# A change to a kernel

A Trainium2 kernel in raw Bass. Each change is traced through the code before it is run; then its result is given, and at the end why.

## The inputs

From the reference program:

~~~python
D_MODEL = 2048
BATCH = 1
SEQ = 256
DEPTH = 1
CHUNK = 64
MEM_LEN = 256
Q_BLOCK = 128
TOKEN_BLOCK = 128
EPS = 1e-6
ROPE_THETA = 10000.0
A_WIDTH = D_MODEL // 2
A_HEADS = 8
A_HEAD_DIM = A_WIDTH // A_HEADS
IDX_HEADS = 16
IDX_DIM = 64
TOP_K_MAX = 256
POOL_WIDTH = D_MODEL // 4
POOL_WINDOWS = (2, 4, 8, 16)
POOL_GROUP = POOL_WIDTH // 4
M_WIDTH = D_MODEL // 4
M_HEADS = 4
M_HEAD_DIM = M_WIDTH // M_HEADS
IN_SPLITS = (A_WIDTH, A_WIDTH, A_WIDTH, IDX_HEADS * IDX_DIM, IDX_DIM, IDX_HEADS, POOL_WIDTH, M_WIDTH)
IN_WIDTH = 3 * A_WIDTH + IDX_HEADS * IDX_DIM + IDX_DIM + IDX_HEADS + POOL_WIDTH + M_WIDTH
MIX_WIDTH = A_WIDTH + POOL_WIDTH + M_WIDTH
PEER_HEADS = 8
N_KEYS = 128
N_EXPERTS = N_KEYS * N_KEYS
PEER_TOPK = 16
PEER_KEY_DIM = 256
kernel_name = 'hybrid_dsa_pool_mem_peer_block'
_drawn_inputs = setup_inputs
def setup_inputs(seed: int = 0) -> dict:
    key = jax.random.key(seed)
    ks = jax.random.split(key, 20)
    f32 = jnp.float32
    def nrm(k, shape, scale):
        return jax.random.normal(k, shape, f32) * scale
    def gain(k, shape):
        return 1.0 + 0.02 * jax.random.normal(k, shape, f32)
    L = DEPTH
    return {
        'x': jax.random.normal(ks[0], (BATCH, SEQ, D_MODEL), f32),
        'mem': jax.random.normal(ks[1], (BATCH, MEM_LEN, D_MODEL), f32),
        'attn_norm_gain': gain(ks[2], (L, D_MODEL)),
        'w_in': nrm(ks[3], (L, D_MODEL, IN_WIDTH), D_MODEL ** -0.5),
        'q_norm_gain': gain(ks[4], (L, A_HEAD_DIM)),
        'k_norm_gain': gain(ks[5], (L, A_HEAD_DIM)),
        'pool_w': nrm(ks[6], (L, len(POOL_WINDOWS), POOL_GROUP, POOL_GROUP), POOL_GROUP ** -0.5),
        'pool_scale': gain(ks[7], (L, POOL_WIDTH)),
        'mem_norm_gain': gain(ks[8], (L, D_MODEL)),
        'w_mem_kv': nrm(ks[9], (L, D_MODEL, 2 * M_WIDTH), D_MODEL ** -0.5),
        'mq_norm_gain': gain(ks[10], (L, M_HEAD_DIM)),
        'mk_norm_gain': gain(ks[11], (L, M_HEAD_DIM)),
        'w_out': nrm(ks[12], (L, MIX_WIDTH, D_MODEL), MIX_WIDTH ** -0.5),
        'ffn_norm_gain': gain(ks[13], (L, D_MODEL)),
        'peer_w_q': nrm(ks[14], (L, D_MODEL, PEER_HEADS * PEER_KEY_DIM), D_MODEL ** -0.5),
        'peer_sub_keys_1': nrm(ks[15], (L, N_KEYS, PEER_KEY_DIM // 2), (PEER_KEY_DIM // 2) ** -0.5),
        'peer_sub_keys_2': nrm(ks[16], (L, N_KEYS, PEER_KEY_DIM // 2), (PEER_KEY_DIM // 2) ** -0.5),
        'peer_u': nrm(ks[17], (L, N_EXPERTS, D_MODEL), D_MODEL ** -0.5),
        'peer_v': nrm(ks[18], (L, N_EXPERTS, D_MODEL), 0.5),
    }
def setup_inputs(seed=0):
    import zlib
    import numpy as np
    out = dict(_drawn_inputs(seed))
    spreads = {}
    factors = {'q_norm_gain': 14.053,
     'k_norm_gain': 11.666,
     'mem_norm_gain': 6.411,
     'mq_norm_gain': 6.713,
     'mk_norm_gain': 7.367,
     'pool_scale': 8.0,
     'ffn_norm_gain': 5.012}
    for name, (base, spread) in spreads.items():
        noise = np.random.default_rng([zlib.crc32(name.encode()), seed]).standard_normal(out[name].shape)
        drawn = base * np.exp(spread * noise) if base else spread * noise
        out[name] = jnp.asarray(drawn.astype(out[name].dtype))
    for name, factor in factors.items():
        out[name] = (out[name] * factor).astype(out[name].dtype)
    return out
~~~

## The kernel

This version passes the check below. Parts that the changes do not touch are left out, as marked.

~~~python
from contextlib import ExitStack
import concourse.bass as bass
from concourse import mybir
import numpy as np
F32 = mybir.dt.float32
F32R = mybir.dt.float32r
U32 = mybir.dt.uint32
ALU = mybir.AluOpType
ACT = mybir.ActivationFunctionType
AX_X = mybir.AxisListType.X
P = 128
D = 2048
S = 256
TB = S // P
KT = D // P
EPS = 1e-6
A_HEADS, M_HEADS, IDX_HEADS = 8, 4, 16
UNIT = 2048
C = 512
CHUNKS = [("km", 0, 0, C), ("vm", 0, 512, C),
          ("qm", 1, 4688, C), ("qi", 1, 3072, C), ("qi", 1, 3584, C), ("ki", 1, 4096, 80), ("q", 1, 0, C),
          ("k", 1, 1024, C), ("q", 1, 512, C), ("k", 1, 1536, C), ("v", 1, 2048, C), ("v", 1, 2560, C),
          ("pu", 1, 4176, C)]
NC = len(CHUNKS)
UNITS_OF = [4 if ch[3] == C else 1 for ch in CHUNKS]
FIRST_OF = [sum(UNITS_OF[:c]) for c in range(NC + 1)]
CHUNK_OF = [c for c in range(NC) for _ in range(UNITS_OF[c])]
N_X = FIRST_OF[2]
N_KI = FIRST_OF[5]
N_OUT = FIRST_OF[-1]
N_WQ = N_OUT + 16
N_EXP = N_WQ + 16
QTR = 32
QUARTERS = P // QTR
N_ALL = N_EXP + 2 * QUARTERS * QTR
NORMED = [c for c in range(NC) if CHUNKS[c][0] in ("q", "k", "qm", "km")]
EVAC_AT = {FIRST_OF[c + 1] + (CHUNKS[c][0] == "ki"): c for c in range(NC)}
TR_CHUNKS = [c for c in range(NC) if CHUNKS[c][0] in ("qi", "ki", "q", "k", "qm", "km")]
TR_STEPS = sorted((FIRST_OF[c + 1] + 2 + part, c, part) for c in TR_CHUNKS for part in range(2)
                  if not (CHUNKS[c][0] == "ki" and part == 0))
TR_AT = {slot: t for t, (slot, _, _) in enumerate(TR_STEPS)}
TR_DONE = {(c, part): t + 1 for t, (_, c, part) in enumerate(TR_STEPS)}
IDX_AT = {26 + g: g for g in range(8)}
TOP_AT = {31 + i: i // 4 for i in range(8)}
HEAD_SLOTS = [16 + i for i in range(M_HEADS)] + [39 + i for i in range(A_HEADS)]
HEADS = len(HEAD_SLOTS)
XT_HEADS = [4, 5, 6, 7, 0, 1, 2, 3, 8, 9, 10, 11]
XT_HEADS_AT = {N_OUT - 3: range(0, 2), N_OUT - 2: range(2, 4), N_OUT - 1: range(4, 8), N_OUT: range(8, 12)}
LOGIT_AT = {x: i for i, x in enumerate(HEAD_SLOTS)}
PROBT_AT = {x + 1: i for i, x in enumerate(HEAD_SLOTS)}
AV_AT = {x + 2: i for i, x in enumerate(HEAD_SLOTS)}
SQUARE_AT = {2: (0, 0), 3: (0, 1), 5: (1, 0), 6: (1, 1)}
PEER_HEADS, PEER_K = 8, 16
SLOTS = PEER_HEADS * PEER_K
GT = 8
GROUPS = S // GT
WIDE = (QUARTERS - 1) * QTR
W_PART = 1024
WIDE_BANKS = (2, 3, 5, 6)
EXP_TILE = 10
ROUTE = 15
PAIR_AT = (7, 11)
V_BANKS = (1, 2, 3, 0, 5, 6, 7, 4)
NOT_ADMISSIBLE = -1e38
TAKEN = -3e38
ATT_SCALE = 128.0 ** -0.5
IDX_SCALE = 64.0 ** -0.5
def u_first(q):
    return N_EXP + 2 * QTR * q
def v_first(q):
    return u_first(q) + QTR
def pool_share(n):
    return 1536 if N_OUT + 2 <= n < N_EXP + QTR + 2 else 1024
def build(nc, a, out):
    with ExitStack() as ctx:
        def sb(name, shape, dt=F32):
            return ctx.enter_context(nc.sbuf_tensor(name, shape, dt))
        def sem(name):
            return ctx.enter_context(nc.semaphore(name))
        resid = sb("resid", [P, TB, D])
        big = sb("big", [P, 2 * QTR * S])
        XT = sb("XT", [P, KT, 2, S], F32R)
# ... lines 83 to 102 left out
        pu_sb = big[:, 2048:3072].rearrange("p (b d) -> p b d", b=TB)
# ... lines 104 to 108 left out
        poolM = big[:, 6144:8192].rearrange("p (g b t) -> p g b t", g=4, b=TB)
# ... lines 110 to 116 left out
        pooldT = scr[:, 0:1024].rearrange("p (g t) -> p g t", g=4)
# ... lines 118 to 132 left out
        poolW = tables[:, 896:1408].rearrange("p (g e) -> p g e", g=4)
        def tile_of(i):
            return i - M_HEADS if i >= M_HEADS else A_HEADS + i
        def mixed_of(i):
            return qmT[:, i, :] if i < M_HEADS else qT[:, i - M_HEADS, :]
# ... lines 138 to 160 left out
        spill = nc.dram_tensor("weights_spill", [QUARTERS - 2, P, S * QTR], F32, kind="Internal").ap()
        bank = [ctx.enter_context(nc.psum_tensor(f"bank{i}", [P, 512], F32)) for i in range(8)]
# ... lines 163 to 166 left out
        poolm_in = sem("poolm_in")
# ... lines 168 to 175 left out
        rstd_done = sem("rstd_done")
# ... lines 177 to 180 left out
        z_evac = sem("z_evac")
# ... lines 182 to 191 left out
        poold_psum = sem("poold_psum")
        poold_evac = sem("poold_evac")
        poolw_psum = sem("poolw_psum")
# ... lines 195 to 199 left out
        probT_evac = sem("probT_evac")
# ... lines 201 to 229 left out
        def eq2_of(s, w):
            first = s * GT * QTR if w == QTR else 0
            return eq2[:, first:first + GT * w].rearrange("p (t j) -> p t j", t=GT)
        def oh2_of(s, w):
            first = s * GT * 2 * QTR if w == QTR else 0
            return oh2[:, first:first + GT * 2 * w].rearrange("p (t q n j) -> p t q n j", t=GT, n=2, j=QTR)
        def xt_before(r):
            return KT * r
        def xt_bank(r, g):
            return bank[5 + g % 3] if r == 1 else bank[4 + g % 4]
        @block.sync
        def _(sp):
            def load_unit(n, slot, src):
                if not (isinstance(n, int) and n < 2):
                    sp.wait_ge(hi_done, n - 1)
                    sp.wait_ge(lo_dve_done, n - 1)
                    sp.wait_ge(lo_pool_done, n - 1)
                sp.dma_start(raw[:, slot, 0:src.shape[-1]], src).then_inc(raw_in[slot], 16)
            def mem_part(i):
                cols = slice(i * C, (i + 1) * C)
                sp.dma_start(ms[:, :, cols], a["mem"].rearrange("(b p) d -> p b d", p=P)[:, :, cols]).then_inc(mem_in[i], 16)
# ... lines 251 to 288 left out
        def _(pool):
            def lo_pool(n, slot, share):
                pool.wait_ge(hi_done, n + 1)
                if not (isinstance(n, int) and n < 2):
                    pool.wait_ge(pe_used, n - 1)
                nc.gpsimd.tensor_tensor(lo[:, slot, 0:share], raw[:, slot, 0:share], hi[:, slot, 0:share].bitcast(F32),
                                        ALU.subtract).then_inc(lo_pool_done, 1)
            def lo_pool_range(first, end):
                with pool.Fori(0, (end - first) // 2) as i:
                    for s in range(2):
                        lo_pool(i * 2 + (first + s), (first + s) % 2, pool_share(first))
            def weigh(g_abs, t0, s, w=QTR):
                pool.wait_ge(oh2_eq, g_abs + 1)
                if w == WIDE:
                    pool.wait_ge(g_psum, g_abs)
                for k in range(w // QTR):
                    ins = nc.gpsimd.tensor_tensor(
                        oh2_of(s, w)[:, :, k, :, :],
                        eq2_of(s, w)[:, :, k * QTR:(k + 1) * QTR].unsqueeze(2).to_broadcast([P, GT, 2, QTR]),
                        gT[:, :, bass.ds(t0, GT)].rearrange("p n t -> p t n").unsqueeze(3).to_broadcast([P, GT, 2, QTR]),
                        ALU.mult)
                ins.then_inc(oh2_done, 1)
# ... lines 311 to 313 left out
            pool.wait_ge(xt_psum, 8)
            pool.dma_start(poolM, a["c_pool"]).then_inc(poolm_in, 16)
            lo_pool_range(10, N_OUT + 1)
            lo_pool(N_OUT + 1, (N_OUT + 1) % 2, pool_share(N_OUT + 1))
# ... lines 318 to 356 left out
        def _(act):
            def make_hi(n):
                act.wait_ge(raw_in[n % 2], 16 * (n // 2 + 1))
                if n >= 2:
                    act.wait_ge(pe_used, n - 1)
                nc.scalar.activation(hi[:, n % 2, :], raw[:, n % 2, :], ACT.Copy).then_inc(hi_done, 1)
            def make_hi_loop(i, n0):
                act.wait_ge(raw_in[n0 % 2], i * 16 + 16 * (n0 // 2 + 1))
                act.wait_ge(pe_used, i * 2 + (n0 - 1))
                nc.scalar.activation(hi[:, n0 % 2, :], raw[:, n0 % 2, :], ACT.Copy).then_inc(hi_done, 1)
            def load_table(function, i):
                nc.scalar.activation(table_junk[:, i:i + 1], ident[:, 0:1], function)
            def square(src, junk, b, o):
                return nc.scalar.activation(junk, src, ACT.Square, accum_out=ssq[:, b, o:o + 1])
            def row_std(r):
                act.wait_ge(var_done, r + 1)
                nc.scalar.activation(rstd[:, r, :], var, ACT.Sqrt).then_inc(std_done, 1)
            def xt_high(psum_round, xt_round, gain, tiles=range(KT)):
                for k in tiles:
                    act.wait_ge(xt_psum, 8 * psum_round + k // 2 + 1)
                    src = xt_bank(psum_round, k // 2)[:, (k % 2) * S:(k % 2 + 1) * S]
                    nc.scalar.activation(XT[:, k, 0, :], src, ACT.Copy, scale=gains[:, gain, k:k + 1]).then_inc(xt_hi, 1)
            def evac_chunk(c):
# ... lines 380 to 391 left out
                for b in range(TB):
                    src = bank[3][:, b * w:(b + 1) * w] if name == "ki" else bank[2 * (c % 2) + b][:, 0:w]
                    ins = nc.scalar.activation(dst[:, b, 0:w], src, ACT.Copy,
                                               scale=rstd[:, CHUNKS[c][1], b:b + 1])
                ins.then_inc(z_evac, 1)
            def head_std(c):
                act.wait_ge(hvar_done, NORMED.index(c) + 1)
                nc.scalar.activation(hstat[:, 2, :], hstat[:, 1, :], ACT.Sqrt).then_inc(hstd_done, 1)
            def evac_transposed(t):
                _, c, part = TR_STEPS[t]
                name, _, first, _ = CHUNKS[c]
                act.wait_ge(tr_psum, t + 1)
                if name == "ki":
                    nc.scalar.activation(kiT, bank[4][:, 0:S], ACT.Copy).then_inc(tr_evac, 1)
                    return
                dst = {"qi": qiT, "q": qT, "k": kT, "qm": qmT, "km": kmT}[name]
                at = (4 * (first // C % 2) if name in ("qi", "q", "k") else 0) + 2 * part
                nc.scalar.activation(dst[:, at:at + 2, :], bank[4][:, :].rearrange("p (h t) -> p h t", h=2), ACT.Copy)\
                    .then_inc(tr_evac, 1)
            def index_relu(g):
                act.wait_ge(idx_psum, g + 1)
                if g >= 1:
                    act.wait_ge(idx_added, g)
                for h in range(2):
                    ins = nc.scalar.activation(relu[:, h, :, :], bank[6 + h][:, :].rearrange("p (j s) -> p j s", j=2),
                                               ACT.Relu, scale=IDX_SCALE)
                ins.then_inc(idx_relu, 1)
            def exponentials(i):
                act.wait_ge(logit_masked, i + 1)
                for b in range(TB):
                    ins = nc.scalar.activation(prob[:, i % 2, b, :], prob[:, i % 2, b, :], ACT.Exp,
                                               bias=astat[:, i % 2, 0, b:b + 1], accum_out=astat[:, i % 2, 1, b:b + 1])
                ins.then_inc(prob_exp, 1)
            def evac_probT(i):
                act.wait_ge(probT_psum, i + 1)
                if i >= 2:
                    act.wait_ge(av_psum, i - 1)
                nc.scalar.activation(probT[:, i % 2, :, :], bank[7][:, :].rearrange("p (b s) -> p b s", b=TB),
                                     ACT.Copy).then_inc(probT_evac, 1)
            def evac_av(i):
                act.wait_ge(av_psum, i + 1)
                nc.scalar.activation(mixed_of(i), bank[5][:, 0:S], ACT.Copy).then_inc(av_evac, 1)
            act.wait_ge(const_in, 16)
            xt_high(0, 0, 0, range(0, 4))
            make_hi(0)
            xt_high(0, 0, 0, range(4, 8))
            for n in range(N_OUT + 1):
                make_hi(n + 1)
                if n - 1 in TR_AT:
                    evac_transposed(TR_AT[n - 1])
# ... lines 442 to 450 left out
                if n - 1 in LOGIT_AT:
                    exponentials(LOGIT_AT[n - 1])
                if n - 1 in PROBT_AT:
                    evac_probT(PROBT_AT[n - 1])
                if n - 1 in AV_AT:
                    evac_av(AV_AT[n - 1])
                if n in XT_HEADS_AT:
                    for i in XT_HEADS_AT[n]:
                        act.wait_ge(av_evac, XT_HEADS[i] + 1)
                        nc.scalar.activation(XT[:, tile_of(XT_HEADS[i]), 0, :], mixed_of(XT_HEADS[i]), ACT.Copy)\
                            .then_inc(xt_hi, 1)
                if n - 1 in [FIRST_OF[c + 1] for c in NORMED]:
                    head_std(FIRST_OF.index(n - 1) - 1)
                if n in SQUARE_AT:
                    r, b = SQUARE_AT[n]
                    for arrived in (mem_in, [x_in])[r]:
                        act.wait_ge(arrived, 16)
                    if r == 1:
                        act.wait_ge(rstd_done, 1)
                    ins = square((ms, resid)[r][:, b, :], xs[:, b, :], b, 0)
                    if b == TB - 1:
                        ins.then_inc(ssq_done, 1)
                        row_std(r)
            load_table(ACT.Sqrt, 2)
            for g in range(2):
                act.wait_ge(poold_psum, g + 1)
                nc.scalar.activation(pooldT[:, 2 * g:2 * g + 2, :], bank[6 + g][:, :].rearrange("p (g t) -> p g t", g=2),
                                     ACT.Copy).then_inc(poold_evac, 1)
            make_hi(N_OUT + 2)
            for g in range(4):
                act.wait_ge(poolw_psum, g // 2 + 1)
                nc.scalar.activation(XT[:, 12 + g, 0, :], bank[6 + g // 2][:, (g % 2) * S:(g % 2 + 1) * S],
                                     ACT.Copy, scale=pscale[:, g:g + 1]).then_inc(xt_hi, 1)
            for oc in range(4):
                for n in range(N_OUT + 4 * oc + 2 + (oc == 0), N_OUT + 4 * oc + 6):
                    make_hi(n)
                act.wait_ge(h_added, oc + 1)
                for b in range(TB):
                    ins = square(resid[:, b, oc * C:(oc + 1) * C], hs[:, b, oc * C:(oc + 1) * C], b, oc)
            ins.then_inc(ssq_done, 1)
            row_std(2)
            xt_high(2, 3, 2)
            for m in range(17):
                if m < 16:
                    make_hi(N_WQ + m + 2)
                if m >= 1:
                    act.wait_ge(key_psum, m)
                    nc.scalar.activation(keysc[:, (m - 1) % 2, :, :],
                                         bank[4 + (m - 1) % 2][:, 0:S].rearrange("p (b n) -> p b n", b=TB), ACT.Copy)\
                        .then_inc(key_evac, 1)
            def gelu(i, j0, q):
                act.wait_ge(comb_done, i * 2 + (16 + q * QTR + j0 + 1))
                nc.scalar.activation(acts[:, bass.ds(i * 2 + j0, 1), :], comb[:, (u_first(q) + j0) % 2, :].unsqueeze(1), ACT.Gelu)\
                    .then_inc(gelu_done, 1)
            def hand_on(g, t0, s):
                act.wait_ge(g_evac, g + (GROUPS + 1))
                nc.scalar.activation(gts[:, bass.ds(t0 * QTR, GT * QTR)], stage[s][:, 0, :, :].rearrange("p t j -> p (t j)"),
                                     ACT.Copy).then_inc(gts_copied, 1)
                act.dma_start(spill[:, :, bass.ds(t0 * QTR, GT * QTR)].rearrange("q p f -> p q f"),
                              stage[s][:, 1:, :, :].rearrange("p q t j -> p q (t j)")).then_inc(spilled[s], 16)
            for q in range(QUARTERS):
                n0 = u_first(q)
                if q == 0:
                    load_table(ACT.Gelu, 0)
                    for first, end in ((0, EXP_TILE), (EXP_TILE, ROUTE - 1)):
# ... lines 516 to 519 left out
                        if end == EXP_TILE:
                            act.wait_ge(pick_shift, 1)
                            nc.scalar.activation(pick, pick, ACT.Exp).then_inc(pick_exp, 1)
                            load_table(ACT.Gelu, 1)
                    make_hi(n0 + ROUTE + 1)
                    gelu(0, ROUTE - 1, 0)
                    for x, dst in enumerate((i1T, i2T)):
# ... lines 527 to 532 left out
                else:
                    with act.Fori(0, QTR // 2 - 1) as i:
                        for s in range(2):
                            make_hi_loop(i, n0 + s + 2)
                            gelu(i, s, q)
                            if q == 1:
                                hand_on(i * 2 + s, i * (2 * GT) + s * GT, s)
                    make_hi(n0 + QTR)
                    gelu(0, QTR - 2, q)
                    if q == 1:
                        hand_on(GROUPS - 2, S - 2 * GT, 0)
                        make_hi(n0 + QTR + 1)
                        gelu(0, QTR - 1, q)
                        hand_on(GROUPS - 1, S - GT, 1)
# ... lines 547 to 562 left out
        def _(dve):
            steps = [0]
            def step(ins):
                steps[0] += 1
                ins.then_inc(dve_step, 1)
            def steps_but(k):
                dve.wait_ge(dve_step, steps[0] - k)
            def link(ins):
                step(ins)
                steps_but(0)
            tt = nc.vector.tensor_tensor
            def lo_dve(n, slot, share):
                dve.wait_ge(hi_done, n + 1)
                if not (isinstance(n, int) and n < 2):
                    dve.wait_ge(pe_used, n - 1)
                tt(lo[:, slot, share:UNIT], raw[:, slot, share:UNIT], hi[:, slot, share:UNIT].bitcast(F32),
                   ALU.subtract).then_inc(lo_dve_done, 1)
            def row_rstd(r):
                dve.wait_ge(ssq_done, r + 1)
                sums = ssq[:, :, 0]
                if r == 2:
                    link(nc.vector.tensor_reduce(ssum, ssq, AX_X, ALU.add))
                    sums = ssum
                nc.vector.tensor_scalar(var, sums, 1.0 / D, EPS, ALU.mult, ALU.add).then_inc(var_done, 1)
                dve.wait_ge(std_done, r + 1)
                nc.vector.reciprocal(rstd[:, r, :], rstd[:, r, :]).then_inc(rstd_done, 1)
                dve.wait_ge(rstd_done, r + 1)
            def xt_low(xt_round, gain, tiles=range(KT)):
                for k in tiles:
                    dve.wait_ge(xt_hi, xt_before(xt_round) + (k | 1) + 1)
                    src = xt_bank(xt_round, k // 2)[:, (k % 2) * S:(k % 2 + 1) * S]
                    nc.vector.scalar_tensor_tensor(XT[:, k, 1, :], src, gains[:, gain, k:k + 1],
                                                   XT[:, k, 0, :].bitcast(F32), ALU.mult, ALU.subtract).then_inc(xt_lo, 1)
            def heads_a(c):
                z = zt[:, c % 2].rearrange("p b (h d) -> p (b h) d", d=P)
                t = tmpA.rearrange("p (h d) -> p h d", d=P)
                dve.wait_ge(z_evac, c + 1)
                link(tt(t, z, z, ALU.mult))
                link(nc.vector.tensor_reduce(hstat[:, 0, :], t, AX_X, ALU.add))
                nc.vector.tensor_scalar(hstat[:, 1, :], hstat[:, 0, :], 1.0 / P, EPS, ALU.mult, ALU.add)\
                    .then_inc(hvar_done, 1)
            def signal_ready(ins, c):
                ins.then_inc(z_ready, 1)
                dve.wait_ge(z_ready, TR_CHUNKS.index(c) + 1)
            def heads_b(c):
                name = CHUNKS[c][0]
                dve.wait_ge(z_evac, c + 1)
                z = zt[:, c % 2]
                if c in NORMED:
# ... lines 612 to 641 left out
            def index_add(g):
                b = g // 4
                dve.wait_ge(idx_relu, g + 1)
                for j in range(2):
                    for h in range(2):
                        head = 2 * (2 * (g % 4) + j) + h
                        ins = nc.vector.scalar_tensor_tensor(score[:, b, :], relu[:, h, j, :], wi[:, b, head:head + 1],
                                                             score[:, b, :], ALU.mult, ALU.add)
                        if (j, h) != (1, 1):
                            link(ins)
                ins.then_inc(idx_added, 1)
                dve.wait_ge(idx_added, g + 1)
            def take_eight(b):
                link(nc.vector.max(top8, score[:, b, :]))
                link(nc.vector.match_replace(score[:, b, :], top8, score[:, b, :], TAKEN))
            def softmax_head(i):
# ... lines 658 to 662 left out
                if i >= M_HEADS:
                    link(nc.vector.scalar_tensor_tensor(prob[:, r, :, :], src, ATT_SCALE, mbias, ALU.mult, ALU.add))
                else:
                    link(nc.vector.tensor_scalar(prob[:, r, :, :], src, ATT_SCALE, None, ALU.mult))
# ... lines 667 to 676 left out
            xt_low(0, 0, range(0, 4))
            lo_dve(0, 0, pool_share(0))
            xt_low(0, 0, range(4, 8))
            for n in range(N_OUT + 1):
                lo_dve(n + 1, (n + 1) % 2, pool_share(n + 1))
                if n < 2:
                    xt_low(0, 0, range(4 * n + 8, 4 * n + 12))
# ... lines 684 to 686 left out
                if n == N_KI + 1:
                    dve.wait_ge(pe_used, N_KI + 1)
                    nc.vector.tensor_reduce(ki_z, bank[2][0:80, :].rearrange("p (n t) -> p t n", n=2), AX_X, ALU.add)\
                        .then_inc(ki_summed, 1)
                if n in [FIRST_OF[c + 1] for c in NORMED]:
                    heads_a(FIRST_OF.index(n) - 1)
                if n - 1 in IDX_AT:
                    index_add(IDX_AT[n - 1])
                if n in TOP_AT:
                    for _ in range(2):
                        take_eight(TOP_AT[n])
                if n == max(TOP_AT) + 1:
                    for b in range(TB):
                        link(nc.vector.tensor_scalar(mbias[:, b, :], score[:, b, :], 0.5 * (TAKEN + NOT_ADMISSIBLE),
                                                     -1e30, ALU.is_gt, ALU.mult))
                if n - 1 in LOGIT_AT:
                    softmax_head(LOGIT_AT[n - 1])
                if n - 1 in [FIRST_OF[c + 1] for c in TR_CHUNKS]:
                    heads_b(FIRST_OF.index(n - 1) - 1)
                if n in XT_HEADS_AT:
                    for i in XT_HEADS_AT[n]:
                        dve.wait_ge(xt_hi, xt_before(2) + i + 1)
                        k = tile_of(XT_HEADS[i])
                        tt(XT[:, k, 1, :], mixed_of(XT_HEADS[i]), XT[:, k, 0, :].bitcast(F32), ALU.subtract)\
                            .then_inc(xt_lo, 1)
                if n in SQUARE_AT and SQUARE_AT[n][1] == TB - 1:
                    row_rstd(SQUARE_AT[n][0])
                if n == 3:
                    dve.wait_ge(mixc_in, 32)
            lo_dve(N_OUT + 2, (N_OUT + 2) % 2, pool_share(N_OUT + 2))
            for g in range(4):
                dve.wait_ge(xt_hi, xt_before(2) + HEADS + (g | 1) + 1)
                nc.vector.scalar_tensor_tensor(XT[:, 12 + g, 1, :], bank[6 + g // 2][:, (g % 2) * S:(g % 2 + 1) * S],
                                               pscale[:, g:g + 1], XT[:, 12 + g, 0, :].bitcast(F32),
                                               ALU.mult, ALU.subtract).then_inc(xt_lo, 1)
            for oc in range(4):
                for n in range(N_OUT + 4 * oc + 2 + (oc == 0), N_OUT + 4 * oc + 6):
                    lo_dve(n, n % 2, pool_share(n))
                dve.wait_ge(pe_used, N_OUT + 4 * oc + 4)
                for b in range(TB):
                    r = resid[:, b, oc * C:(oc + 1) * C]
                    ins = tt(r, r, bank[2 * (oc % 2) + b][:, :], ALU.add)
                ins.then_inc(h_added, 1)
            row_rstd(2)
            for oc in range(4):
                cols = slice(oc * C, (oc + 1) * C)
                for b in range(TB):
                    ins = nc.vector.tensor_scalar(hs[:, b, cols], resid[:, b, cols], rstd[:, 2, b:b + 1], None, ALU.mult)
                ins.then_inc(rows_scaled, 1)
            xt_low(3, 2)
            def best_eight(lists, half):
                cols, others = slice(8 * half, 8 * half + 8), len(lists) - 1
                for values, best, where in lists:
                    steps_but(others)
                    step(nc.vector.max(best[:, cols], values))
                for values, best, where in lists:
                    steps_but(others)
                    step(nc.vector.max_index(where[:, cols], best[:, cols], values))
                if half == 0:
                    for values, best, where in lists:
                        steps_but(others)
                        step(nc.vector.match_replace(values, best[:, cols], values, TAKEN))
            def add_halves(b):
                nc.vector.tensor_reduce(comb[:, b, :], bank[b][:, :].rearrange("p (n t) -> p t n", n=2), AX_X, ALU.add)\
                    .then_inc(comb_done, 1)
            def combine_query(m):
                if m >= 2:
                    dve.wait_ge(key_psum, m - 1)
                dve.wait_ge(pe_used, N_WQ + m + 1)
                add_halves((N_WQ + m) % 2)
            def combine_tile(j, q, b):
                if not (isinstance(j, int) and q == 0 and j < 2):
                    dve.wait_ge(gelu_done, j + (q * QTR - 1))
                dve.wait_ge(pe_used, j + (u_first(q) + 1))
                add_halves(b)
            def key_list(m, b):
                return keysc[:, m % 2, b, :], v16[:, b, m, :], ix16[:, b, m, :]
            def pair_list(b, h):
                step(tt(cand[:, b, :].rearrange("p (a c) -> p a c", a=16),
                        v16[:, b, 2 * h, :].unsqueeze(2).to_broadcast([P, 16, 16]),
                        v16[:, b, 2 * h + 1, :].unsqueeze(1).to_broadcast([P, 16, 16]), ALU.add))
                return cand[:, b, :], pick[:, b, h, :], ci[:, b, 16 * h:16 * h + 16]
            for m in range(17):
# ... lines 770 to 781 left out
                if m < 16:
                    lo_dve(n + 2, n % 2, pool_share(n + 2))
                if m >= 1:
                    best_eight(lists, 1)
            steps_but(0)
            def positions():
                nc.vector.tensor_copy(ixf, ix16)
                pairs = ci.rearrange("p b (h k) -> p (b h) k", h=8)
                halves = cab.rearrange("p b (h w) k -> p (b h) w k", w=2)
                nc.vector.tensor_single_scalar(halves[:, :, 0, :], pairs, 4, ALU.logical_shift_right)
                link(nc.vector.tensor_single_scalar(halves[:, :, 1, :], pairs, 15, ALU.bitwise_and))
                link(nc.vector.tensor_copy(abf, cab))
            def entries(b, first, end):
                for a in range(first, end):
                    ins = nc.vector.scalar_tensor_tensor(
                        sel[:, a, :, :], abf[:, b, :, :], float(a),
                        ixf[:, b, :, a].unsqueeze(2).to_broadcast([P, 16, 16]), ALU.is_equal, ALU.mult)
                link(ins)
            def picked(b, which):
                nc.vector.tensor_reduce(isel[:, which, b, :].rearrange("p (h k) -> p h k", h=8),
                                        sel.rearrange("p a (h w) k -> p w h k a", w=2)[:, which], AX_X, ALU.add).then_inc(slots_picked, 1)
                dve.wait_ge(slots_picked, 2 * b + which + 1)
            def take_weights(g_abs, t0, s):
                dve.wait_ge(g_psum, g_abs + 1)
                nc.vector.tensor_reduce(gts[:, bass.ds(t0 * QTR, GT * QTR)].rearrange("p (t j) -> p t j", j=QTR),
                                        bank[2 + s][:, :].rearrange("p (t n j) -> p t j n", t=GT, n=2), AX_X, ALU.add)\
                    .then_inc(g_evac, 1)
            def take_wide(g, s, uses):
                if not (isinstance(g, int) and g < 2):
                    dve.wait_ge(gts_copied, g - 1)
                    dve.wait_ge(spilled[s], uses * 16)
                dve.wait_ge(g_psum, g + (GROUPS + 1))
                for i, x in enumerate(WIDE_BANKS):
                    ins = nc.vector.tensor_reduce(
                        stage[s][:, :, 2 * i:2 * i + 2, :].rearrange("p q t j -> p t q j"),
                        bank[x][:, 0:4 * WIDE].rearrange("p (t q n j) -> p t q j n", t=2, n=2, j=QTR), AX_X, ALU.add)
                ins.then_inc(g_evac, 1)
            def one_hots(t0, s, tiles=slice(0, QTR), after=None):
                w = tiles.stop - tiles.start
                if after is not None:
                    dve.wait_ge(oh2_done, after)
                tt(eq2_of(s, w), iota[:, tiles].unsqueeze(1).to_broadcast([P, GT, w]),
                   i2T[:, bass.ds(t0, GT)].unsqueeze(2).to_broadcast([P, GT, w]), ALU.is_equal).then_inc(oh2_eq, 1)
                tt(oh1[:, s, :, :], iota.unsqueeze(1).to_broadcast([P, GT, P]),
                   i1T[:, bass.ds(t0, GT)].unsqueeze(2).to_broadcast([P, GT, P]), ALU.is_equal).then_inc(oh1_done, 1)
            def one_hots_wide(g, t0, s):
                one_hots(t0, s, slice(QTR, P), g + GROUPS)
            for j in range(ROUTE):
# ... lines 830 to 838 left out
                if j == 7:
                    link(nc.vector.tensor_copy(gsum, pick[:, :, :, 0]))
                    tt(pick, pick, gsum.unsqueeze(3).to_broadcast([P, TB, 8, 16]), ALU.subtract).then_inc(pick_shift, 1)
                    positions()
                if j == 8:
# ... lines 844 to 861 left out
            link(nc.vector.tensor_copy(gT[:, 0, :].bitcast(F32R), bank[6][:, 0:S]))
            tt(gT[:, 1, :], bank[6][:, 0:S], gT[:, 0, :], ALU.subtract).then_inc(gsplit_done, 1)
            dve.wait_ge(slots_evac, 2)
            for s in range(2):
# ... lines 866 to 883 left out
            for q in range(QUARTERS):
# ... lines 885 to 905 left out
                def last_tile():
                    n = u_first(q) + QTR - 1
                    combine_tile(QTR - 1, q, n % 2)
                    if q == 1:
                        take_wide(GROUPS - 1, 1, GROUPS // 2 - 1)
                    lo_dve(n + 2, n % 2, pool_share(n + 2))
                def weighted(j, s):
                    if not isinstance(j, int):
                        j = bass.ds(j, 1)
                        x, g = acts[:, j, :].rearrange("p o t -> p (o t)"), gts_tj[:, :, j].rearrange("p t o -> p (t o)")
                    else:
                        x, g = acts[:, j, :], gts_tj[:, :, j]
                    tt(prod[:, s, :], x, g, ALU.mult).then_inc(prod_done, 1)
                def weighted_low(count, s):
                    dve.wait_ge(ah_done, count)
                    tt(al[:, s, :], prod[:, s, :], ah[:, s, :].bitcast(F32), ALU.subtract).then_inc(al_done, 1)
                if q == 1:
                    last_tile()
# ... lines 924 to 950 left out
                for i, x in enumerate(V_BANKS):
# ... lines 952 to 955 left out
                    r = resid[:, x // 4, (x % 4) * C:(x % 4 + 1) * C]
                    tt(r, r, bank[x][:, :], ALU.add).then_inc(v_added, 1)
                if q < QUARTERS - 1:
                    lo_dve(n + 1, (n + 1) % 2, pool_share(n + 1))
        @block.tensor
        def _(pe):
            def unit_there(n):
                pe.wait_ge(hi_done, n + 1)
                pe.wait_ge(lo_dve_done, n + 1)
                pe.wait_ge(lo_pool_done, n + 1)
            def transpose_rows(src, xt_round, pairs=range(KT // 2)):
                banks = 3 if xt_round == 1 else 4
                for g in pairs:
                    if xt_round == 0 and g % 2 == 0:
                        pe.wait_ge(mem_in[g // 2], 16)
                    if g >= banks:
                        pe.wait_ge(xt_lo, xt_before(xt_round) + 2 * (g - banks) + 2)
                    for k in (2 * g, 2 * g + 1):
                        for b in range(TB):
                            ins = nc.tensor.transpose(xt_bank(xt_round, g)[:, (k % 2) * S + b * P:(k % 2) * S + (b + 1) * P],
                                                      src[:, b, k * P:(k + 1) * P], ident)
                    ins.then_inc(xt_psum, 1)
            def project(n, banks, k0, nk, w, xt_round=None):
                slot = n % 2
                unit_there(n)
                for k in range(nk):
                    if xt_round is not None:
                        pe.wait_ge(xt_lo, xt_before(xt_round) + k0 + k + 1)
                    wh, wl = hi[:, slot, k * w:(k + 1) * w], lo[:, slot, k * w:(k + 1) * w]
                    for b in range(TB):
                        xh, xl = (XT[:, k0 + k, part, b * P:(b + 1) * P] for part in range(2))
                        first, last = k0 + k == 0, k0 + k == KT - 1
                        o = bank[banks + b][:, 0:w]
                        nc.tensor.matmul(o, xh, wh, start=first, stop=False)
                        nc.tensor.matmul(o, xh, wl, start=False, stop=False)
                        ins = nc.tensor.matmul(o, xl, wh, start=False, stop=last)
                ins.then_inc(pe_used, 1)
            def project_ki(slot):
                unit_there(N_KI)
                for k in range(KT):
                    wh, wl = hi[:, slot, 80 * k:80 * k + 80], lo[:, slot, 80 * k:80 * k + 80]
                    nc.tensor.matmul(bank[2][0:80, :], wh, XT[:, k, :, :].rearrange("p n t -> p (n t)"),
                                     start=(k == 0), stop=False, skip_group_check=True)
                    ins = nc.tensor.matmul(bank[2][0:80, 0:S], wl, XT[:, k, 0, :], start=False, stop=(k == KT - 1),
                                           skip_group_check=True)
                ins.then_inc(pe_used, 1)
            def transpose_ki():
                pe.wait_ge(ki_summed, 1)
                for b in range(TB):
                    ins = nc.tensor.transpose(bank[3][:, 80 * b:80 * b + 80], ki_z[:, b * P:(b + 1) * P], ident[0:80, 0:80])
                ins.then_inc(ki_psum, 1)
# ... lines 1007 to 1020 left out
            def index_scores(g):
                b, pairs = g // 4, (2 * (g % 4), 2 * (g % 4) + 1)
                if g >= 1:
                    pe.wait_ge(idx_relu, g)
                pe.wait_ge(tr_evac, TR_DONE[5, 1])
                for j, pair in enumerate(pairs):
                    for h in range(2):
                        rows = slice(64 * h, 64 * h + 64)
                        ins = nc.tensor.matmul(bank[6 + h][:, j * S:(j + 1) * S], qiT[rows, pair, b * P:(b + 1) * P],
                                               kiT[rows, :], start=True, stop=True)
                ins.then_inc(idx_psum, 1)
            def logits(i):
# ... lines 1033 to 1042 left out
                for b in range(TB):
                    ins = nc.tensor.matmul(bank[6][:, b * S:(b + 1) * S], ql[:, b * P:(b + 1) * P], kl,
                                           start=True, stop=True)
                ins.then_inc(logit_psum, 1)
            def transpose_probs(i):
                pe.wait_ge(prob_ready, i + 1)
                if i >= 1:
                    pe.wait_ge(probT_evac, i)
                for k in range(TB):
                    for b in range(TB):
                        ins = nc.tensor.transpose(bank[7][:, k * S + b * P:k * S + (b + 1) * P],
                                                  prob[:, i % 2, b, k * P:(k + 1) * P], ident)
                ins.then_inc(probT_psum, 1)
            def times_v(i):
                pe.wait_ge(probT_evac, i + 1)
                if i >= 1:
                    pe.wait_ge(av_evac, i)
                h = i - M_HEADS
                pe.wait_ge(z_evac, 2 if i < M_HEADS else 11 if h < 4 else 12)
                for k in range(TB):
                    vv = vm_sb[:, k, i * P:(i + 1) * P] if h < 0 else v_sb[:, k, h * P:(h + 1) * P]
                    ins = nc.tensor.matmul(bank[5][:, 0:S], vv, probT[:, i % 2, k, :], start=(k == 0), stop=(k == TB - 1))
                ins.then_inc(av_psum, 1)
            pe.wait_ge(const_in, 16)
            transpose_rows(ms, 0, range(0, 4))
            for n in range(N_OUT):
                c = CHUNK_OF[n]
                if n == FIRST_OF[c] and c >= 2:
                    pe.wait_ge(z_evac, c - 1)
                u, nk = n - FIRST_OF[c], KT // UNITS_OF[c]
                if n == N_KI:
                    project_ki(n % 2)
                else:
                    project(n, 2 * (c % 2), u * nk, nk, C, 0 if c == 0 else 1 if c == 2 else None)
                if n == N_KI + 1:
                    transpose_ki()
                if n < 2:
                    transpose_rows(ms, 0, range(2 * n + 4, 2 * n + 6))
                if n == N_X - 4:
                    pe.wait_ge(x_in, 16)
                    pe.wait_ge(xt_lo, xt_before(1))
                if N_X - 4 <= n < N_X:
                    g = 2 * (n - N_X + 4)
                    transpose_rows(resid, 1, range(g, g + 2))
                if n in TR_AT:
                    transpose_heads(TR_AT[n])
                if n in IDX_AT:
                    index_scores(IDX_AT[n])
                if n in LOGIT_AT:
                    logits(LOGIT_AT[n])
                if n in PROBT_AT:
                    transpose_probs(PROBT_AT[n])
                if n in AV_AT:
                    times_v(AV_AT[n])
            pe.wait_ge(poolm_in, 16)
            pe.wait_ge(z_evac, NC)
            pe.wait_ge(probT_evac, HEADS)
            for g in range(4):
                for b in range(TB):
                    ins = nc.tensor.matmul(bank[6 + g // 2][:, (g % 2) * S:(g % 2 + 1) * S], pu_sb[:, b, g * P:(g + 1) * P],
                                           poolM[:, g, b, :], start=(b == 0), stop=(b == TB - 1))
                if g % 2:
                    ins.then_inc(poold_psum, 1)
            for oc in range(4):
                if oc >= 2:
                    pe.wait_ge(h_added, oc - 1)
                for u in range(4):
                    if oc == 0 and u == 1:
                        pe.wait_ge(poold_evac, 2)
                        for g in range(4):
                            ins = nc.tensor.matmul(bank[6 + g // 2][:, (g % 2) * S:(g % 2 + 1) * S], poolW[:, g, :],
                                                   pooldT[:, g, :], start=True, stop=True)
                            if g % 2:
                                ins.then_inc(poolw_psum, 1)
                    if oc == 0 and u < 3:
                        pe.wait_ge(xt_lo, xt_before(2) + (4, 12, 12)[u])
                    if oc == 0 and u == 3:
                        pe.wait_ge(xt_lo, xt_before(3))
                    project(N_OUT + 4 * oc + u, 2 * (oc % 2), 4 * u, 4, C)
            for oc in range(4):
                pe.wait_ge(rows_scaled, oc + 1)
                transpose_rows(hs, 3, range(2 * oc, 2 * oc + 2))
            def expert_products(slot, b, xt_round=None):
                for k in range(KT):
                    if xt_round is not None:
                        pe.wait_ge(xt_lo, xt_before(xt_round) + k + 1)
                    wh, wl = hi[:, slot, k * P:(k + 1) * P], lo[:, slot, k * P:(k + 1) * P]
                    nc.tensor.matmul(bank[b][:, :], wh, XT[:, k, :, :].rearrange("p n t -> p (n t)"),
                                     start=(k == 0), stop=False, skip_group_check=True)
                    ins = nc.tensor.matmul(bank[b][:, 0:S], wl, XT[:, k, 0, :], start=False, stop=(k == KT - 1),
                                           skip_group_check=True)
                ins.then_inc(pe_used, 1)
            for m in range(17):
                if m < 16:
                    n = N_WQ + m
                    unit_there(n)
                    if m >= 2:
                        pe.wait_ge(comb_done, m - 1)
                    else:
                        pe.wait_ge(h_added, 4)
                    expert_products(n % 2, n % 2, 3 if m == 0 else None)
                if m >= 1:
                    pe.wait_ge(comb_done, m)
                    if m >= 3:
                        pe.wait_ge(key_evac, m - 2)
                    for b in range(TB):
                        ins = nc.tensor.matmul(bank[4 + (m - 1) % 2][:, b * P:(b + 1) * P],
                                               comb[:, (N_WQ + m - 1) % 2, b * P:(b + 1) * P], keysT[:, (m - 1) % 2, :],
                                               start=True, stop=True)
                    ins.then_inc(key_psum, 1)
            def tile(j, q, n0):
                unit_there(j + u_first(q))
                pe.wait_ge(comb_done, j + (16 + q * QTR - 1))
                expert_products(n0 % 2, n0 % 2)
            def group(g_abs, s):
                pe.wait_ge(oh1_done, g_abs + 1)
                pe.wait_ge(oh2_done, g_abs + 1)
                if not (isinstance(g_abs, int) and g_abs < 2):
                    pe.wait_ge(g_evac, g_abs - 1)
                for t in range(GT):
                    ins = nc.tensor.matmul(bank[2 + s][:, 2 * t * QTR:2 * (t + 1) * QTR].rearrange("p (n j) -> p n j", n=2),
                                           oh1[:, s, t, :], oh2_of(s, QTR)[:, t, 0, :, :], start=True, stop=True)
                ins.then_inc(g_psum, 1)
            def wide_group(g, s):
                pe.wait_ge(oh1_done, g + (GROUPS + 1))
                pe.wait_ge(oh2_done, g + (GROUPS + 1))
                pe.wait_ge(g_evac, g + GROUPS)
                for t in range(GT):
                    ins = nc.tensor.matmul(bank[WIDE_BANKS[t // 2]][:, t % 2 * 2 * WIDE:(t % 2 + 1) * 2 * WIDE], oh1[:, s, t, :],
                                           oh2_of(0, WIDE)[:, t, :, :, :].rearrange("p q n j -> p (q n j)"), start=True, stop=True)
                ins.then_inc(g_psum, 1)
            def v_products(n, slot, s, first=False, last=False, unit_of_q=None):
                unit_there(n)
                for x in V_BANKS:
                    b, c = x // 4, x % 4
                    if unit_of_q is not None and x == 0:
                        pe.wait_ge(comb_done, 16 + (unit_of_q + 1) * QTR)
                    xh, xl = ah[:, s, b * P:(b + 1) * P], al[:, s, b * P:(b + 1) * P]
# ... lines 1181 to 1248 left out
    def rope(half):
        inv = (np.float32(10000.0) ** (-np.arange(half, dtype=np.float32) / np.float32(half))).astype(np.float32)
        ang = (pos[:, None] * inv[None, :]).astype(np.float32)
        t = np.stack([np.cos(ang), np.sin(ang)]).astype(np.float32)
        return np.ascontiguousarray(t.reshape(2, TB, P, half).transpose(2, 0, 1, 3))
# ... lines 1254 to 1267 left out
def units(w, width):
    n = w.shape[1] // width
    k = UNIT // width
    t = w.reshape(KT // k, k, P, n, width)
    return t.transpose(3, 0, 2, 1, 4).reshape(n * (KT // k), P, k * width)
def kernel(**inputs):
# ... lines 1274 to 1298 left out
    aps = {n: nc.dram_tensor(f"in_{n}", v.shape, F32, kind="ExternalInput").ap() for n, v in arrays.items()}
    out = nc.dram_tensor("out_h", (S, D), F32, kind="ExternalOutput").ap()
# ... lines 1301 to 1304 left out
~~~

## The check

Each version is built for the chip and then run in the instruction-level simulator with its race detector on. The run must end, and the outputs must be finite and agree with the reference within bounds. A version can fail by a data race, a semaphore race, a deadlock, NaN or inf, wrong values, a read of memory that it has not written, or a refusal by the build. The simulator fills memory that was never written with NaN and refuses most reads of bytes that still belong to an earlier tile.

## Change 1, to the kernel above

~~~diff
--- before.py
+++ after.py
@@ -472,17 +472,18 @@
                         ins.then_inc(ssq_done, 1)
                         row_std(r)
             load_table(ACT.Sqrt, 2)
+            make_hi(N_OUT + 2)
             for g in range(2):
                 act.wait_ge(poold_psum, g + 1)
                 nc.scalar.activation(pooldT[:, 2 * g:2 * g + 2, :], bank[6 + g][:, :].rearrange("p (g t) -> p g t", g=2),
                                      ACT.Copy).then_inc(poold_evac, 1)
-            make_hi(N_OUT + 2)
+            make_hi(N_OUT + 3)
             for g in range(4):
                 act.wait_ge(poolw_psum, g // 2 + 1)
                 nc.scalar.activation(XT[:, 12 + g, 0, :], bank[6 + g // 2][:, (g % 2) * S:(g % 2 + 1) * S],
                                      ACT.Copy, scale=pscale[:, g:g + 1]).then_inc(xt_hi, 1)
             for oc in range(4):
-                for n in range(N_OUT + 4 * oc + 2 + (oc == 0), N_OUT + 4 * oc + 6):
+                for n in range(N_OUT + 4 * oc + 2 + 2 * (oc == 0), N_OUT + 4 * oc + 6):
                     make_hi(n)
                 act.wait_ge(h_added, oc + 1)
                 for b in range(TB):
@@ -713,19 +714,20 @@
                     row_rstd(SQUARE_AT[n][0])
                 if n == 3:
                     dve.wait_ge(mixc_in, 32)
-            lo_dve(N_OUT + 2, (N_OUT + 2) % 2, pool_share(N_OUT + 2))
+            for n in (N_OUT + 2, N_OUT + 3):
+                lo_dve(n, n % 2, pool_share(n))
             for g in range(4):
                 dve.wait_ge(xt_hi, xt_before(2) + HEADS + (g | 1) + 1)
                 nc.vector.scalar_tensor_tensor(XT[:, 12 + g, 1, :], bank[6 + g // 2][:, (g % 2) * S:(g % 2 + 1) * S],
                                                pscale[:, g:g + 1], XT[:, 12 + g, 0, :].bitcast(F32),
                                                ALU.mult, ALU.subtract).then_inc(xt_lo, 1)
             for oc in range(4):
-                for n in range(N_OUT + 4 * oc + 2 + (oc == 0), N_OUT + 4 * oc + 6):
+                for n in range(N_OUT + 4 * oc + 2 + 2 * (oc == 0), N_OUT + 4 * oc + 6):
                     lo_dve(n, n % 2, pool_share(n))
                 dve.wait_ge(pe_used, N_OUT + 4 * oc + 4)
                 for b in range(TB):
                     r = resid[:, b, oc * C:(oc + 1) * C]
-                    ins = tt(r, r, bank[2 * (oc % 2) + b][:, :], ALU.add)
+                    ins = tt(r, r, bank[2 * ((oc + 1) % 2) + b][:, :], ALU.add)
                 ins.then_inc(h_added, 1)
             row_rstd(2)
             for oc in range(4):
@@ -1094,31 +1096,37 @@
                     transpose_probs(PROBT_AT[n])
                 if n in AV_AT:
                     times_v(AV_AT[n])
-            pe.wait_ge(poolm_in, 16)
-            pe.wait_ge(z_evac, NC)
-            pe.wait_ge(probT_evac, HEADS)
-            for g in range(4):
-                for b in range(TB):
-                    ins = nc.tensor.matmul(bank[6 + g // 2][:, (g % 2) * S:(g % 2 + 1) * S], pu_sb[:, b, g * P:(g + 1) * P],
-                                           poolM[:, g, b, :], start=(b == 0), stop=(b == TB - 1))
-                if g % 2:
-                    ins.then_inc(poold_psum, 1)
+            def pool_difference():
+                pe.wait_ge(poolm_in, 16)
+                pe.wait_ge(z_evac, NC)
+                pe.wait_ge(probT_evac, HEADS)
+                for g in range(4):
+                    for b in range(TB):
+                        ins = nc.tensor.matmul(bank[6 + g // 2][:, (g % 2) * S:(g % 2 + 1) * S],
+                                               pu_sb[:, b, g * P:(g + 1) * P], poolM[:, g, b, :],
+                                               start=(b == 0), stop=(b == TB - 1))
+                    if g % 2:
+                        ins.then_inc(poold_psum, 1)
+            def pool_product():
+                pe.wait_ge(poold_evac, 2)
+                for g in range(4):
+                    ins = nc.tensor.matmul(bank[6 + g // 2][:, (g % 2) * S:(g % 2 + 1) * S], poolW[:, g, :],
+                                           pooldT[:, g, :], start=True, stop=True)
+                    if g % 2:
+                        ins.then_inc(poolw_psum, 1)
             for oc in range(4):
                 if oc >= 2:
                     pe.wait_ge(h_added, oc - 1)
                 for u in range(4):
-                    if oc == 0 and u == 1:
-                        pe.wait_ge(poold_evac, 2)
-                        for g in range(4):
-                            ins = nc.tensor.matmul(bank[6 + g // 2][:, (g % 2) * S:(g % 2 + 1) * S], poolW[:, g, :],
-                                                   pooldT[:, g, :], start=True, stop=True)
-                            if g % 2:
-                                ins.then_inc(poolw_psum, 1)
                     if oc == 0 and u < 3:
                         pe.wait_ge(xt_lo, xt_before(2) + (4, 12, 12)[u])
                     if oc == 0 and u == 3:
                         pe.wait_ge(xt_lo, xt_before(3))
-                    project(N_OUT + 4 * oc + u, 2 * (oc % 2), 4 * u, 4, C)
+                    project(N_OUT + 4 * oc + u, 2 * ((oc + 1) % 2), 4 * u, 4, C)
+                    if oc == 0 and u == 0:
+                        pool_difference()
+                    if oc == 0 and u == 1:
+                        pool_product()
             for oc in range(4):
                 pe.wait_ge(rows_scaled, oc + 1)
                 transpose_rows(hs, 3, range(2 * oc, 2 * oc + 2))
~~~

### Trace

1. The hunks, in order.
 - ACT, after the main loop: `make_hi(N_OUT + 2)` moves ahead of the two `pooldT` evacuations. `make_hi(N_OUT + 3)` takes its old place, ahead of the four `XT[:, 12 + g, 0, :]` writes. The oc = 0 range starts one later. It touches hi slots, hi_done and pe_used.
 - DVE: `lo_dve` runs for N_OUT+2 and N_OUT+3 before the pool tiles' low parts, and the oc = 0 range starts one later. The residual add reads `bank[2 * ((oc + 1) % 2) + b]`.
 - PE: the pool matmuls become `pool_difference()`, after project u = 0, and `pool_product()`, after project u = 1. The output projection uses banks `2 * ((oc + 1) % 2)`.

2. Constants. Twelve chunks of four units and one of one unit give N_OUT = 49, so N_WQ = 65. FIRST_OF is 0, 4, 8, 12, 16, 20, 21, 25, 29, 33, 37, 41, 45, 49. The last chunk, pu (c = 12), is units 45 to 48 in banks 0 and 1. The second v chunk (c = 11) is units 41 to 44 in banks 2 and 3.

3. Unit counts. ACT: the main loop ends with make_hi(50), then 51, 52, then oc = 0 gives range(49+2+2, 55) = 53, 54. oc = 1 gives 55 to 58, and oc = 3 gives 63 to 66. The query loop starts at N_WQ+0+2 = 67. No unit is skipped or repeated. DVE: 50, then 51, 52, then 53, 54, then 55 onward. The two engines agree.

4. Banks of the first projection. `project(49, 2, ...)` now starts before `pe.wait_ge(z_evac, NC)`. Can it overwrite chunk 11 in banks 2 and 3 before ACT has read it? The wait at c = 12 is `pe.wait_ge(z_evac, c - 1)`, which is 11. That covers chunks 0 to 10 only, so it does not close the question.
 HEAD_SLOTS ends at 46, so AV_AT maps 48 to i = 11. At n = 48 PE runs times_v(11) with h = 7, and `pe.wait_ge(z_evac, 2 if i < M_HEADS else 11 if h < 4 else 12)` waits for 12. EVAC_AT keys rise with c (ki at 22, the next at 25), so a count of 12 means that chunk 11 has been evacuated. This wait stands on PE's queue before project(49). Part of evac_chunk is left out; its final `ins.then_inc(z_evac, 1)`, on the second block's read, is printed.

5. The other banks. oc = 0 uses 2 and 3; oc = 1 uses 0 and 1; oc = 2 uses 2 and 3; oc = 3 uses 0 and 1. At oc = 1, banks 0 and 1 held chunk 12; `pe.wait_ge(z_evac, NC)` in pool_difference precedes it on PE. oc = 2 waits h_added 1, and DVE's oc = 0 add reads bank 2*1 + b, banks 2 and 3. oc = 3 waits h_added 2, whose add read banks 0 and 1. The index matches on both sides. DVE's add waits pe_used 49+4*oc+4, so it reads finished sums. While it reads 2 and 3, PE writes 0 and 1. The Trainium skill's PSUM page makes two engines on one bank and quadrant an error; none meet here.

6. After the projection. The last pair used is now 0 and 1, and the query units write bank n%2: unit 65 writes bank 1 and unit 66 bank 0. Is the oc = 3 sum read first? For m < 2 the line is `pe.wait_ge(h_added, 4)`, and the fourth increment follows both reads of oc = 3. That covers both banks; from m = 2, `comb_done` takes over.

7. Accumulation across the moved pool matmuls. project(49) opens groups in banks 2 and 3 with start at k = 0, each over the full 512 columns. pool_difference and pool_product write only banks 6 and 7. The skill's PSUM page confines the cleared bits to the bank being written, so the open sums survive.

8. Banks 6 and 7. Is logits(11) in bank 6 finished with? transpose_probs(11) waits `prob_ready` 12, which follows the softmax (body left out), and pool_difference still waits probT_evac 12. pool_product overwrites both banks after `pe.wait_ge(poold_evac, 2)`, when both pooldT reads are done. ACT's XT reads wait poolw_psum 1 or 2. DVE's reads wait xt_hi at 32+12+(g|1)+1, so both ACT reads of that bank have ended.

9. Deadlock, forward from unit 49. project(49) needs hi_done 50, lo_dve_done 50, lo_pool_done 50 and xt_lo 36. make_hi(49) and lo_dve(49) run at n = 48, and `lo_pool_range(10, N_OUT + 1)` covers units 10 to 49. The four tiles come at n = 46 and 47, heads 4 to 7 into tiles 0 to 3, which are the tiles that u = 0 reads. Nothing there needs project(49).
 ACT's make_hi(51) waits pe_used 50, which is project(49); PE now issues that before the pool matmuls. ACT then waits poold_psum, and PE's pool_difference needs z_evac 13 and probT_evac 12, both from ACT's main loop. (The printed lines omit the evac_chunk call, but EVAC_AT has 49 as its key and the loop reaches n = 49.)

10. Next trips. make_hi(52) waits pe_used 51, which is project(50). That project needs hi_done 51 from make_hi(50), lo_dve(50), `lo_pool(N_OUT + 1, ...)` and xt_lo 44. All twelve heads are handled by n = 49 on ACT and DVE, before ACT's make_hi(51) and DVE's lo_dve(51). So project(50) finishes without make_hi(52) or the pool tiles.
 pool_product then needs poold_evac 2, which ACT signalled before make_hi(52). ACT goes on to XT 12 to 15. project(51) needs unit 51 and xt_lo 44. project(52) needs unit 52 and xt_lo 48. DVE's lo_dve(52) waits hi_done 53 and pe_used 51, then produces the four lows. make_hi(53) waits pe_used 52 and make_hi(54) waits 53; both follow on PE. No cycle appears.

11. Raw loads. make_hi(52) needs raw slot 0 loaded for the 27th time. `load_unit` waits hi_done 51 and both lo counts 51, which unit 50 supplies. The SP and Pool lines around these units are left out. From the printed waits, lo_pool(51) and lo_pool(52) need only hi_done 52, 53 and pe_used 50, 51.

12. Slot reuse. make_hi(51) writes hi slot 1 after pe_used 50, once unit 49 has been read. make_hi(52) writes slot 0 after pe_used 51. lo_dve carries the same thresholds. An engine-attached increment marks completion, by the skill's PSUM page, so these are true ends of reading.

13. XT reuse and pool operands. Tiles 12 to 15 were last read by unit 48. ACT passed pe_used 49 at make_hi(50), before it writes them. Tiles 4 to 7, written at n = 49, lie outside the tiles that project(49) reads.
 Could some writer of `pu_sb`, `poolM` or `poolW` count on pe_used 50 or 51 following the pool matmuls? The printed consumers of those counts write only hi, lo and raw. h_added 1 follows pe_used 53, after pool_product, so the `hs` writes keep their order. Left-out SP and Pool lines cannot be settled.

14. Waits removed and names. Every wait of the old pool blocks appears again in the two functions. What moved ahead of them is project(49) and, for poold_evac, project(50). Neither reads pooldT or poolW. Both functions are defined before their calls and use operands already present, in the same shapes.

15. Weighing. The riskiest access is project(49) writing banks 2 and 3 without the z_evac 13 wait; times_v(11)'s wait for z_evac 12 closes it. The reordered ACT chain has no cycle, and the bank swap is consistent on PE and DVE. What remains is a left-out SP or Pool line tied to the old order. The forecast is a pass.

Verdict before the run: it passes the check (chance of passing: 88 in 100).

### Result

The version passed the check.

## Why change 1 passed

A near version failed with a data race:

~~~text
PsumBankConflict: PSUM bank conflict (core 0): Activation READ(bank0) and the earlier PE WRITE(bank0) both use PSUM bank 0, partitions 0-31, and nothing orders them: the earlier instruction is PE instruction #1451 and engine Activation is only synchronized with PE instructions through #1442.
Prior Instruction I-6613 :  PE Matmult out=[dt.float32@bank0_set:[[512, 128], [1, 512]]] in=[dt.float32r@hi_set+2560:[[4096, 128], [1, 512]], dt.float32r@XT_set+512:[[8192, 128], [1, 128]]] start_tensor_calc=False stop_tensor_calc=False tile_size=(128, 128) tile_position=(0, 0) 
[cut]
~~~

From that version to this one:

~~~diff
--- before.py
+++ after.py
@@ -728,5 +728,5 @@
                 for b in range(TB):
                     r = resid[:, b, oc * C:(oc + 1) * C]
-                    ins = tt(r, r, bank[2 * (oc % 2) + b][:, :], ALU.add)
+                    ins = tt(r, r, bank[2 * ((oc + 1) % 2) + b][:, :], ALU.add)
                 ins.then_inc(h_added, 1)
             row_rstd(2)
@@ -1123,5 +1123,5 @@
                     if oc == 0 and u == 3:
                         pe.wait_ge(xt_lo, xt_before(3))
-                    project(N_OUT + 4 * oc + u, 2 * (oc % 2), 4 * u, 4, C)
+                    project(N_OUT + 4 * oc + u, 2 * ((oc + 1) % 2), 4 * u, 4, C)
                     if oc == 0 and u == 0:
                         pool_difference()
~~~

The change lets PE start `project(49, ...)` before `pool_difference()`, so before `pe.wait_ge(z_evac, NC)`. The last chunk, pu (c = 12), sits in banks 0 and 1, and ACT reads them late, for z_evac 13. The place most easily broken is therefore the bank pair of the first output projection. `project(N_OUT + 4 * oc + u, 2 * ((oc + 1) % 2), 4 * u, 4, C)` sends oc = 0 to banks 2 and 3. Their earlier content, chunk 11, is evacuated by then: `times_v(11)`, at n = 48, waits z_evac 12 on PE's own queue.

The near version kept `2 * (oc % 2)`, so oc = 0 wrote banks 0 and 1. Its message names an Activation read of bank0 against an earlier PE write of bank0 that nothing orders. The printed operand `hi_set+2560` lies in the odd slot, which fits unit 49; the pair is likely a matmul of `project(49)` and the evacuation of pu.

The rule comes from the message, and the Trainium skill's PSUM page agrees: two engines on one bank and quadrant must be ordered. DVE's add uses the same `(oc + 1) % 2`, so it reads the banks that were written.

The trace in hindsight. The forecast was right. Step 4 decided it: chunk 11 is closed by the z_evac 12 wait in times_v(11). Step 5 places `pe.wait_ge(z_evac, NC)` before oc = 1 reaches banks 0 and 1, the pair that the near version wrote too early. Recounted: N_OUT = 49, pu in units 45 to 48, xt_before(2) = 32, four tiles giving 36 and twelve giving 44. Steps 4 and 9 rest partly on the left-out body and call of evac_chunk, step 8 on softmax_head, steps 11 and 13 on left-out SP and Pool lines. The pass settles those doubts for the simulator only; a chip run is not run.

To carry over. When a PE projection is moved ahead of a wait on evacuations, list which PSUM banks still hold unread chunks, and check that an earlier wait on PE's queue covers the banks it now writes and that the consumer's bank index changed with it.
